# A change to a kernel

A Trainium2 kernel in raw Bass. Each change is traced through the code before it is run; then its result is given, and at the end why.

## The inputs

From the reference program:

~~~python
D_MODEL = 1024
BATCH = 1
SEQ = 512
DEPTH = 2
N_HEADS = 4
HEAD_DIM = D_MODEL // N_HEADS
BLOCK = 128
D_FF = 2816
N_EXPERTS = 8
TOP_K = 2
D_FF_EXPERT = D_FF // 4
PLE_DIM = 256
N_A = DEPTH // 2
N_B = DEPTH - N_A
N_DENSE = (DEPTH + 1) // 2
N_MOE = DEPTH // 2
DEEPNORM_ALPHA = (2.0 * DEPTH) ** 0.25
DEEPNORM_BETA = (8.0 * DEPTH) ** -0.25
FORGET_BIAS_INIT = 2.0
LN_EPS = 1e-5
kernel_name = "yoco_stickbreak_fox_moe_deepnorm"
_drawn_inputs = setup_inputs
def setup_inputs(seed: int = 0) -> dict:
    key = jax.random.key(seed)
    ks = jax.random.split(key, 20)
    d = D_MODEL
    f32 = jnp.float32
    sd = d ** -0.5
    beta = DEEPNORM_BETA
    nrm = lambda k, shape: jax.random.normal(k, shape, f32)
    x = nrm(ks[0], (BATCH, SEQ, d))
    p = nrm(ks[1], (DEPTH, BATCH, SEQ, PLE_DIM))
    qkv_col_scale = jnp.concatenate([jnp.ones((2 * d,), f32), jnp.full((d,), beta, f32)])
    a_w_qkv = nrm(ks[2], (N_A, d, 3 * d)) * sd * qkv_col_scale
    a_w_o = nrm(ks[3], (N_A, d, d)) * sd * beta
    kvf_col_scale = jnp.concatenate([jnp.ones((d,), f32), jnp.full((d,), beta, f32),
                                     jnp.ones((N_HEADS,), f32)])
    kvf_w = nrm(ks[4], (d, 2 * d + N_HEADS)) * sd * kvf_col_scale
    kvf_b_f = FORGET_BIAS_INIT + 0.1 * nrm(ks[5], (N_HEADS,))
    b_w_q = nrm(ks[6], (N_B, d, d)) * sd
    b_w_o = nrm(ks[7], (N_B, d, d)) * sd * beta
    ffn_w_gu = nrm(ks[8], (N_DENSE, d, 2 * D_FF)) * sd
    ffn_w_down = nrm(ks[9], (N_DENSE, D_FF, d)) * (D_FF ** -0.5) * beta
    moe_w_router = nrm(ks[10], (N_MOE, d, N_EXPERTS)) * sd
    moe_w_gu = nrm(ks[11], (N_MOE, N_EXPERTS, d, 2 * D_FF_EXPERT)) * sd
    moe_w_down = nrm(ks[12], (N_MOE, N_EXPERTS, D_FF_EXPERT, d)) * (D_FF_EXPERT ** -0.5) * beta
    ple_w_proj = nrm(ks[13], (DEPTH, PLE_DIM, d)) * (PLE_DIM ** -0.5) * beta
    ple_w_gate = nrm(ks[14], (DEPTH, d, d)) * sd
    ln_g = 1.0 + 0.02 * nrm(ks[15], (DEPTH, 2, d))
    ln_b = 0.02 * nrm(ks[16], (DEPTH, 2, d))
    return {"x": x, "p": p, "a_w_qkv": a_w_qkv, "a_w_o": a_w_o,
            "kvf_w": kvf_w, "kvf_b_f": kvf_b_f, "b_w_q": b_w_q, "b_w_o": b_w_o,
            "ffn_w_gu": ffn_w_gu, "ffn_w_down": ffn_w_down,
            "moe_w_router": moe_w_router, "moe_w_gu": moe_w_gu, "moe_w_down": moe_w_down,
            "ple_w_proj": ple_w_proj, "ple_w_gate": ple_w_gate,
            "ln_g": ln_g, "ln_b": ln_b}
def setup_inputs(seed=0):
    import zlib
    import numpy as np
    out = dict(_drawn_inputs(seed))
    spreads = {}
    factors = {'kvf_b_f': 64.0}
    for name, (base, spread) in spreads.items():
        noise = np.random.default_rng([zlib.crc32(name.encode()), seed]).standard_normal(out[name].shape)
        drawn = base * np.exp(spread * noise) if base else spread * noise
        out[name] = jnp.asarray(drawn.astype(out[name].dtype))
    for name, factor in factors.items():
        out[name] = (out[name] * factor).astype(out[name].dtype)
    return out
~~~

## The kernel

This version passes the check below. Parts that the changes do not touch are left out, as marked.

~~~python
from contextlib import ExitStack
import concourse.bass as bass
from concourse import mybir
F32 = mybir.dt.float32
R32 = mybir.dt.float32r
U32 = mybir.dt.uint32
I32 = mybir.dt.int32
ACT = mybir.ActivationFunctionType
ALU = mybir.AluOpType
AX = mybir.AxisListType
P = 128
SEQ = 512
D = 1024
KD = D // P
TT = SEQ // P
H = 4
DH = D // H
DT = DH // P
FF = 2816
KF = FF // P
NE = 8
FE = 704
FC = (3 * P, FE - 3 * P)
KE = -(-FE // P)
FE_LAST = FE - (KE - 1) * P
PD = 256
KP = PD // P
# ... lines 28 to 32 left out
BIG = 3e38
RAW = 4
SPLIT = 2
DEEP = 4
CH = 1536
WID = [SEQ - n * P for n in range(TT)]
OFF = [sum(WID[:n]) for n in range(TT)]
TRI = sum(WID)
# ... lines 41 to 46 left out
BASE, SIZE, COUNT, NEXT_SIZE = {}, {}, {}, {}
_at = 0
for _n, (_name, _count, _size) in enumerate(PHASES):
    BASE[_name], SIZE[_name], COUNT[_name] = _at, _size, _count
# ... lines 51 to 74 left out
    return 2 + t if half == 0 and n <= 2 else 4 + t
def share(t, n):
    return 1 if t < n - 1 else TT - n + 1
# ... lines 78 to 89 stand in the diff
    if name in EARLY and isinstance(q, int) and RAW * q + j < BASE[name] + 2:
        return [j + 2] if j == 0 else []
    return [j + 1]
def quads(eng, name, step, peel=False):
    first, rounds = BASE[name] // RAW, COUNT[name] // RAW
    start = 1 if name in EARLY else 0
# ... lines 96 to 108 left out
def build(nc, x, p, a_w_qkv, a_w_o, kvf_w, kvf_b_f, b_w_q, b_w_o, ffn_w_gu, ffn_w_down,
          moe_w_router, moe_w_gu, moe_w_down, ple_w_proj, ple_w_gate, ln_g, ln_b, out):
    with ExitStack() as ctx:
        base = (nc.sbuf_base + 63) // 64 * 64
        place = [base]
        def at(name, shape, dt, offset):
            return nc.alloc_sbuf_tensor_at(name, shape, dt, offset=offset)
        def sb(name, shape, dt=F32):
            n = 4
            for s in shape[1:]:
                n *= s
            t = at(name, shape, dt, place[0])
            place[0] += (n + 31) // 32 * 32
            return t
        def sem(name):
            return ctx.enter_context(nc.semaphore(name))
        x_exact = sb("x_exact", [P, KD, SEQ])
        work0 = place[0]
        x_hi = sb("x_hi", [P, KD, SEQ], R32)
        x_lo = sb("x_lo", [P, KD, SEQ], R32)
        raw = [sb(f"raw{i}", [P, CH]) for i in range(RAW)]
        w_hi = [sb(f"w_hi{i}", [P, CH], R32) for i in range(SPLIT)]
        w_lo = [sb(f"w_lo{i}", [P, CH], R32) for i in range(SPLIT)]
        ident = sb("ident", [P, P])
        ones = sb("ones", [P, P])
# ... lines 134 to 137 left out
        cum = sb("cum", [P, P])
        keep = sb("keep", [P, P])
        floor_a = sb("floor_a", [P, P])
        clip_b = sb("clip_b", [P, P])
        ln_rows = sb("ln_rows", [64, P])
        ln_cols = sb("ln_cols", [P, 64])
# ... lines 144 to 159 stand in the diff
        logits = sb("logits", [P, TT, NE])
        top = sb("top", [P, TT, NE])
        top_at = sb("top_at", [P, TT, NE], U32)
# ... lines 163 to 178 left out
        G = (place[0] + 63) // 64 * 64
        KB = 1024
# ... lines 181 to 183 left out
        q_hi = at("q_hi", [P, KD, SEQ], R32, G)
        q_lo = at("q_lo", [P, KD, SEQ], R32, G + 16 * KB)
        k_hi = at("k_hi", [P, KD, SEQ], R32, G + 32 * KB)
        k_lo = at("k_lo", [P, KD, SEQ], R32, G + 48 * KB)
        v_hi = at("v_hi", [P, TT, D], R32, G + 64 * KB)
        v_lo = at("v_lo", [P, TT, D], R32, G + 80 * KB)
# ... lines 190 to 226 left out
        raw_mem = work0 + 32 * KB
# ... lines 228 to 231 left out
        gate_lo = w_lo + [at(f"gate_lo{i}", [P, 2 * 512], R32, raw_mem + 6 * i * KB) for i in range(RAW)]
        wk = lambda name, shape, dt, o: at(name, shape, dt, work0 + o)
        ln_a = wk("ln_a", [P, TRI], F32, 0)
        sp = wk("sp", [P, TRI], F32, 5 * KB)
        sp_hi = wk("sp_hi", [P, TRI], R32, 10 * KB)
        sp_lo = wk("sp_lo", [P, TRI], R32, 15 * KB)
# ... lines 238 to 248 stand in the diff
        x_dram = nc.dram_tensor("x_dram", (SEQ, D), F32, kind="Internal").ap()
        y_dram = nc.dram_tensor("y_dram", (2 * SEQ + P, D), F32, kind="Internal").ap()
        raw_loaded = [sem(f"raw_loaded{i}") for i in range(RAW)]
        last_loaded = [sem(f"last_loaded{i}") for i in range(2)]
        small_loaded = sem("small_loaded")
# ... lines 254 to 260 left out
        chunk_done = sem("chunk_done")
        drained = sem("drained")
# ... lines 263 to 267 left out
        turned = sem("turned")
# ... lines 269 to 298 left out
        mixed = sem("mixed")
        mix_hi = sem("mix_hi")
        mix_lo = sem("mix_lo")
        f_done = sem("f_done")
        f_turned = sem("f_turned")
# ... lines 304 to 315 stand in the diff
        w_turned = sem("w_turned")
        wt_hi_ready = sem("wt_hi_ready")
        wt_ready = sem("wt_ready")
# ... lines 319 to 378 left out
        def _(sp_eng):
# ... lines 380 to 412 left out
            def load_small():
                sp_eng.dma_start(w_f[:, :, :], cols(kvf_w, 2 * D, H)).then_inc(small_loaded, 16)
                sp_eng.dma_start(w_r[:, :, :], cols(moe_w_router[0], 0, NE)).then_inc(small_loaded, 16)
# ... lines 416 to 422 stand in the diff
                    load_q(q, i, j, last)
            quads(sp_eng, "q0", q0_step)
            load_small()
            load_p(0)
            quads(sp_eng, "k0", from_cols(a_w_qkv[0], D))
            quads(sp_eng, "v0", v_step(a_w_qkv[0], 2 * D))
            quads(sp_eng, "o0", from_cols(a_w_o[0], 0))
            quads(sp_eng, "gu", gu_step)
# ... lines 431 to 441 stand in the diff
                if c < RAW:
                    sp_eng.wait_ge(lo_ready, L0 - RAW + c + 1)
                e, c = (e, c - RAW) if c >= RAW else (e - 1, c + 12 - RAW)
# ... lines 445 to 448 left out
            with experts(nc, sp_eng) as e:
                for c in range(8):
                    half, up, kh = c // 4, c // 2 % 2, c % 2
                    col = up * FE + half * FC[0]
                    src = moe_w_gu[0][bass.ds(e, 1), kh * 4 * P:(kh + 1) * 4 * P, col:col + FC[half]]
                    raw_free(e, c)
                    sp_eng.dma_start(flat(c % RAW, 4, FC[half]), src.rearrange("e (k p) n -> p (e k) n", p=P)
                                     ).then_inc(raw_loaded[c % RAW], 16)
                for c in range(4):
                    full, r0, col = (3, 2)[c % 2], c % 2 * 3 * P, c // 2 * 512
                    raw_free(e, 8 + c)
                    src = moe_w_down[0][bass.ds(e, 1), r0:r0 + full * P, col:col + 512]
                    sp_eng.dma_start(flat(c, 3, 512)[:, 0:full, :], src.rearrange("e (k p) n -> p (e k) n", p=P)
                                     ).then_inc(raw_loaded[c], 16)
                    if c % 2:
                        src = moe_w_down[0][bass.ds(e, 1), (KE - 1) * P:FE, col:col + 512]
                        sp_eng.dma_start(raw[c][0:FE_LAST, 1024:1536], src.rearrange("e p n -> (e p) n")
                                         ).then_inc(last_loaded[c // 2], 16)
            def gate1_step(q, i, j, last):
# ... lines 468 to 470 left out
                else:
                    sp_eng.wait_ge(lo_ready, L0 + 8 * NE + max(c - RAW, c - RAW + (c < RAW + 2)))
# ... lines 473 to 480 left out
            for t in range(TT):
                sp_eng.dma_start(y_one[:, t, :], y_dram[t * P:(t + 1) * P, :]).then_inc(y_first_loaded[t], 16)
                sp_eng.dma_start(y_two[:, t, :], y_dram[SEQ + t * P:SEQ + (t + 1) * P, :]).then_inc(y_loaded[t], 16)
            for t in range(TT):
                for h in range(2):
                    f = slice(h * 512, (h + 1) * 512)
                    sp_eng.wait_ge(out_ready, 2 * t + h + 1)
                    sp_eng.dma_start(out.rearrange("b (t p) d -> (b p) t d", p=P)[:, t, f], y_one[:, t, f]).then_inc(out_stored, 16)
            sp_eng.wait_ge(out_stored, 16 * 2 * TT)
# ... lines 490 to 496 stand in the diff
            pool.wait_ge(built, 1)
            cuts = [(ident, ALU.not_equal, 1.0, 1, -1),
                    (neg_incl_f, ALU.is_ge, 0.0, 1, -1),
                    (cum, ALU.is_ge, 0.0, -1, 1),
# ... lines 501 to 503 left out
            for t, op, fill, mult, step in cuts:
                pool.affine_select(out=t[:, :], in_=t[:, :], pattern=[[step, P]], compare_op=op, fill=fill,
                                   base=0, channel_multiplier=mult).then_inc(built, 1)
# ... lines 507 to 570 left out
        def _(pe):
            def mm3(o, s_hi, s_lo, m_hi, m_lo, start, stop):
                pe.matmul(o, s_hi, m_hi, start=start, stop=False, skip_group_check=True)
                pe.matmul(o, s_hi, m_lo, start=False, stop=False, skip_group_check=True)
                return pe.matmul(o, s_lo, m_hi, start=False, stop=stop, skip_group_check=True)
            def weights(q, j):
                pe.wait_ge(lo_ready, 4 * q + j + 1)
# ... lines 578 to 585 left out
                else:
                    pe.wait_ge(lo_ready, others_count(e, c))
# ... lines 588 to 594 stand in the diff
                            return
                        weights(q, 1)
                        free_of(DRAINED[name])
                        if name == "gate0":
                            pe.wait_ge(proj_out, 1)
                        for k in range(KD + LAG):
                            if k < KD:
                                pe.wait_ge(turned_lo if name == "q0" else x_ready, arriving + k + 1)
                            for c, kk in ((0, k), (1, k - LAG)):
                                if 0 <= kk < KD:
                                    w = slice(kk * P, (kk + 1) * P)
                                    mm = mm3(bank[c][:, :], w_hi[c][:, w], w_lo[c][:, w], m_hi[:, kk, :], m_lo[:, kk, :],
                                             kk == 0, kk == KD - 1)
                                    if kk == KD - 1:
                                        mm.then_inc(chunk_done, 1)
                        return
                    weights(q, j)
                    if name == "gate0" and i == 0 and j == 2:
                        pe.wait_ge(proj_out, 2)
                    if not isinstance(i, int) or i or ahead:
                        free_of(DRAINED[name] + 4 * i + j - 3)
                    elif j == 0:
                        free_of(DRAINED[name])
                    for k in range(KD):
                        w = slice(k * P, (k + 1) * P)
# ... lines 620 to 626 stand in the diff
                    if j % 2 == 0:
                        free_of(DRAINED[name] + (0 if i == 0 and j == 0 else 4 * i + j - 2))
                    for t in range(TT):
                        for k in range(4):
                            w, kk = slice(k * 256, (k + 1) * 256), j % 2 * 4 + k
                            mm = mm3(bank[j // 2 * 4 + t][:, 0:256], x_hi[:, kk, t * P:(t + 1) * P],
                                     x_lo[:, kk, t * P:(t + 1) * P], w_hi[j % 2][:, w], w_lo[j % 2][:, w],
                                     kk == 0, kk == KD - 1)
                    mm.then_inc(chunk_done, 1)
                quads(pe, name, step)
            def mean(n, k):
                name, per = (("o0", 1), ("down", 2), ("o1", 1))[n]
                pe.wait_ge(drained, DRAINED[name] + per * (k + 1))
# ... lines 640 to 648 left out
            def turn_p(layer):
                pe.wait_ge(p_loaded, 16 * (layer + 1))
                for k in range(KP):
                    for t in range(TT):
                        mm = pe.transpose(bank[6 + k][:, t * P:(t + 1) * P], p_tok[:, t, k * P:(k + 1) * P], ident[:, :])
                    mm.then_inc(turned, 1)
# ... lines 655 to 686 left out
            tiles("q0", x_hi, x_lo, arriving=0)
            tiles("k0", x_hi, x_lo, ahead=1)
# ... lines 689 to 736 left out
            tiles("gu", x_hi, x_lo, arriving=0)
            def down_step(q, i, j, last):
# ... lines 739 to 741 left out
                for k in range(KF // 2):
                    w, kk = slice(k * P, (k + 1) * P), j % 2 * (KF // 2) + k
                    mm = mm3(bank[j // 2][:, :], w_hi[j % 2][:, w], w_lo[j % 2][:, w], h_hi[:, kk, :], h_lo[:, kk, :],
                             kk == 0, kk == KF - 1)
                mm.then_inc(chunk_done, 1)
            pe.wait_ge(drained, DRAINED["down"])
# ... lines 748 to 753 left out
            tiles("gate0", x_hi, x_lo, arriving=KD)
            tiles("q1", x_hi, x_lo, arriving=2 * KD)
            pe.wait_ge(small_loaded, 48)
            pe.wait_ge(embedded, KD)
# ... lines 758 to 804 stand in the diff
                pe.wait_ge(wt_ready, TT * (h + 1))
                pe.wait_ge(mix_lo, KD + DT * h)
# ... lines 807 to 823 stand in the diff
            for k in range(KD):
                mean(2, k)
# ... lines 826 to 885 left out
            q0 = BASE["moe"] // RAW
            def first_half(t, c, e):
                half, up, kh = c // 4, c // 2 % 2, c % 2
                for k in range(4):
                    w, kk = slice(k * FC[half], (k + 1) * FC[half]), kh * 4 + k
# ... lines 891 to 894 left out
            def second_half(t, c):
                for k in range(3):
                    kk = c % 2 * 3 + k
# ... lines 898 to 983 left out
        def _(act):
            def split_hi(q, j, n, last64=None):
                act.wait_ge(raw_loaded[j], 16 * (q + 1))
                if not isinstance(q, int) or 4 * q + j >= SPLIT:
                    act.wait_ge(chunk_done, 4 * q + j - 1)
                if last64 is None:
                    act.copy(w_hi[j % 2][:, 0:n], raw[j][:, 0:n]).then_inc(hi_ready, 1)
                else:
                    act.wait_ge(last_loaded[j // 2], last64)
                    act.copy(w_hi[j % 2][:, 0:1024], raw[j][:, 0:1024])
                    act.copy(w_hi[j % 2][0:FE_LAST, 1024:1536], raw[j][0:FE_LAST, 1024:1536]).then_inc(hi_ready, 1)
            def second_early(name):
                split_hi(BASE[name] // RAW, 1, SIZE[name])
            def ahead(name, q, j, last):
                n = NEXT_SIZE[name] if last else SIZE[name]
                for c in ahead_of(name, j, q) if n else []:
                    split_hi(q + c // RAW, c % RAW, n)
            def deep_ahead(q, i, j):
                if 4 * i + j + DEEP - 1 < COUNT["gate1"]:
                    c = 4 * q + j + DEEP - 1
# ... lines 1004 to 1015 stand in the diff
                    if j % 2 == 0:
                        return
                    act.wait_ge(chunk_done, 4 * q + j + 1)
                    g = 2 * i + j // 2
                    for t in range(TT):
                        op = act.copy(v_hi[:, t, g * 256:(g + 1) * 256], bank[j // 2 * 4 + t][:, 0:256])
                    op.then_inc(out_hi, 2)
                quads(act, name, step, peel=True)
            def sum_hi(n, k):
                act.wait_ge(summed, KD * n + k + 1)
                act.copy(x_hi[:, k, :], x_exact[:, k, :]).then_inc(y_hi_ready, 1)
# ... lines 1027 to 1034 left out
            def project_out(j):
                act.wait_ge(chunk_done, BASE["proj0"] + j + 1)
# ... lines 1037 to 1100 left out
            tiles_hi("q0", q_hi, SCALE)
            tiles_hi("k0", k_hi)
            values_hi("v0")
            def mix_high(h):
                for d in range(DT):
                    act.wait_ge(mixed, DT * h + d + 1)
                    act.copy(q_hi[:, DT * (h % H) + d, :], bank[6 + d][:, :]).then_inc(mix_hi, 1)
            act.preload_act_table_set("natural_log_exp_and_others")
            act.wait_ge(drained, DRAINED["o0"])
            for h in range(H):
                for g, group in enumerate(((3, 2, 1), (0,))):
                    lo, hi = OFF[group[-1]], OFF[group[0]] + WID[group[0]]
# ... lines 1113 to 1119 left out
                    act.activation(ln_a[:, lo:hi], ln_a[:, lo:hi], ACT.Exp, scale=-1.0).then_inc(exped, 1)
                    act.wait_ge(exped, 2 * h + g + 1)
                    act.activation(ln_a[:, lo:hi], ln_a[:, lo:hi], ACT.Ln, bias=1.0).then_inc(logged, 1)
                for g, (lo, hi) in enumerate(((OFF[1], TRI), (0, OFF[1]))):
                    act.wait_ge(sp_ready, 2 * h + g + 1)
                    act.copy(sp_hi[:, lo:hi], sp[:, lo:hi]).then_inc(sp_hi_ready, 1)
# ... lines 1126 to 1136 left out
            def gu_step(q, i, j, last):
# ... lines 1138 to 1141 left out
                act.wait_ge(chunk_done, 4 * q + j + 1)
                act.activation(h_tmp[j // 2][:, :], bank[j - 1][:, :], ACT.Silu).then_inc(gated, 1)
                act.wait_ge(hidden, m + 1)
                act.copy(h_hi[:, m, :], h_tmp[j // 2][:, :]).then_inc(out_hi, 2)
            quads(act, "gu", gu_step, peel=True)
            residual_hi("down", 1)
            turned_p(0)
# ... lines 1149 to 1188 stand in the diff
                act.wait_ge(rows_turned, t + 1)
                act.copy(x_rows[:, t, 0:512], bank[t % 2 * 2][:, :])
                act.copy(x_rows[:, t, 512:1024], bank[t % 2 * 2 + 1][:, :]).then_inc(rows_copied, 1)
# ... lines 1192 to 1194 left out
            act.activation(g_exp[:, :], g_diff[:, :], ACT.Exp).then_inc(gate_exp, 1)
            turned_p(1)
            quads(act, "proj1", lambda q, i, j, last: ahead("proj1", q, j, last))
            q0 = BASE["moe"] // RAW
# ... lines 1199 to 1273 left out
            def spread(t):
                act.wait_ge(centre_ready, t + 1)
                act.activation(x_back[:, t, :], y_two[:, t, :], ACT.Square, bias=row_stats[:, 1, t:t + 1],
                               accum_out=row_stats[:, 2, t:t + 1]).then_inc(spread_ready, 1)
# ... lines 1278 to 1312 left out
        def _(dve):
            def minus(dst, a, b):
                return dve.tensor_tensor(dst, a, b, ALU.subtract)
            def split_lo(q, j, n, last64=False):
                dve.wait_ge(hi_ready, 4 * q + j + 1)
                if last64:
                    minus(w_lo[j % 2][:, 0:1024], raw[j][:, 0:1024], w_hi[j % 2][:, 0:1024].bitcast(F32))
                    minus(w_lo[j % 2][0:FE_LAST, 1024:1536], raw[j][0:FE_LAST, 1024:1536],
                          w_hi[j % 2][0:FE_LAST, 1024:1536].bitcast(F32)).then_inc(lo_ready, 1)
                else:
                    minus(w_lo[j % 2][:, 0:n], raw[j][:, 0:n], w_hi[j % 2][:, 0:n].bitcast(F32)).then_inc(lo_ready, 1)
            def second_early(name):
                split_lo(BASE[name] // RAW, 1, SIZE[name])
            def ahead(name, q, j, last):
# ... lines 1327 to 1329 left out
            def deep_ahead(q, i, j):
                if 4 * i + j + DEEP - 1 < COUNT["gate1"]:
                    c, n = 4 * q + j + DEEP - 1, SIZE["gate1"]
                    dve.wait_ge(hi_ready, c + 1)
                    minus(w_lo[c % DEEP][:, 0:n], raw[c % RAW][:, 0:n], w_hi[c % DEEP][:, 0:n].bitcast(F32)
                          ).then_inc(lo_ready, 1)
# ... lines 1336 to 1347 stand in the diff
                    if j % 2 == 0:
                        return
                    g = 2 * i + j // 2
                    c = slice(g * 256, (g + 1) * 256)
                    dve.wait_ge(out_hi, OUT_HI[name] + 2 * (g + 1))
                    for t in range(TT):
                        op = low(v_lo[:, t, c], bank[j // 2 * 4 + t][:, 0:256], v_hi[:, t, c])
                    op.then_inc(drained, 2)
                quads(dve, name, step, peel=True)
            def sum_exact(k, psum):
                dve.scalar_tensor_tensor(out=x_exact[:, k, :], in0=x_exact[:, k, :], scalar=ALPHA, in1=psum,
                                         op0=ALU.mult, op1=ALU.add).then_inc(summed, 1)
# ... lines 1360 to 1365 left out
            def residual(name, n):
                def step(q, i, j, last):
                    ahead(name, q, j, last)
                    if name != "down":
                        dve.wait_ge(chunk_done, 4 * q + j + 1)
                        add_residual(n, 4 * i + j, bank[j][:, :]).then_inc(drained, 1)
                    elif j % 2:
                        dve.wait_ge(chunk_done, 4 * q + j + 1)
                        add_residual(n, 2 * i + j // 2, bank[j // 2][:, :]).then_inc(drained, 2)
                quads(dve, name, step, peel=True)
            def norm(n):
# ... lines 1377 to 1389 left out
                def scale(k):
# ... lines 1391 to 1457 left out
            tiles_lo("q0", q_hi, q_lo, SCALE)
            tiles_lo("k0", k_hi, k_lo)
# ... lines 1460 to 1465 left out
            for h in range(H):
                for g, group in enumerate(((3, 2, 1), (0,))):
                    lo, hi = OFF[group[-1]], OFF[group[0]] + WID[group[0]]
# ... lines 1469 to 1484 left out
                for g, n in enumerate(reversed(range(TT))):
                    dve.wait_ge(tail_done, TT * h + g + 1)
                    dve.tensor_tensor(a_diag[:, n, :], bank[n][:, 0:P], floor_a[:, :], ALU.min).then_inc(diag_cut, 1)
                if h:
                    dve.wait_ge(mixed, DT * h)
                for g, (lo, hi) in enumerate(((OFF[1], TRI), (0, OFF[1]))):
                    dve.wait_ge(a_ready, TT * h + (TT - 1, TT)[g])
                    dve.tensor_copy(a_hi[:, lo:hi], ln_a[:, lo:hi]).then_inc(a_hi_ready, 1)
                    dve.wait_ge(a_hi_ready, 2 * h + g + 1)
                    minus(a_lo[:, lo:hi], ln_a[:, lo:hi], a_hi[:, lo:hi].bitcast(F32)).then_inc(a_lo_ready, 1)
# ... lines 1495 to 1497 left out
            def gu_step(q, i, j, last):
# ... lines 1499 to 1503 left out
                dve.tensor_tensor(t[:, :], t[:, :], bank[j][:, :], ALU.mult).then_inc(hidden, 1)
                dve.wait_ge(out_hi, OUT_HI["gu"] + 2 * (m + 1))
                minus(h_lo[:, m, :], t[:, :], h_hi[:, m, :].bitcast(F32)).then_inc(drained, 2)
            quads(dve, "gu", gu_step, peel=True)
            residual("down", 1)
            turned_p(0)
            norm(1)
            gate(0)
# ... lines 1512 to 1571 stand in the diff
            dve.wait_ge(router_done, 1)
            dve.tensor_copy(logits_e[:, :], bank[5][0:NE, :]).then_inc(route_step, 1)
# ... lines 1574 to 1580 left out
            minus(g_diff[:, :], top[:, :, 1], top[:, :, 0]).then_inc(route_step, 1)
# ... lines 1582 to 1592 left out
            dve.tensor_tensor(sel_any[:, :, :], sel[:, 0, :, :], sel[:, 1, :, :], ALU.add).then_inc(route_step, 1)
# ... lines 1594 to 1653 left out
            q0 = BASE["moe"] // RAW
# ... lines 1655 to 1787 left out
~~~

## The check

Each version is built for the chip and then run in the instruction-level simulator with its race detector on. The run must end, and the outputs must be finite and agree with the reference within bounds. A version can fail by a data race, a semaphore race, a deadlock, NaN or inf, wrong values, a read of memory that it has not written, or a refusal by the build. The simulator fills memory that was never written with NaN and refuses most reads of bytes that still belong to an earlier tile. The race detector takes semaphore waits and drains, with what follows from them, as order. Queue order serves between TensorE's matmuls and transposes, except in the row-tile case below; on another engine it does not order a compute instruction's write after an earlier compute instruction's read, whatever the distance. It also counts as data races, when nothing orders them, two engines on one PSUM bank and 32-partition quadrant, reads included; two matmuls from different row tiles of one tiling mode into one bank and quadrant; and two Pool instructions in which different Q7 cores both read or both write the same 16 partitions, the cores being counted from each operand's start partition. A wait on an engine's compute instruction covers its earlier compute instructions. Most reads of SBUF or PSUM bytes last written under another tensor's name are refused, padding included.

## Change 1, to the kernel above

~~~diff
--- before.py
+++ after.py
@@ -78,12 +78,12 @@
 DRAINED, _n = {}, 0
 for _name in ("q0", "k0", "v0", "o0", "gu", "down", "proj0", "gate0", "q1", "k1", "v1", "o1", "proj1", "turn", "gate1"):
     DRAINED[_name] = _n
-    _n += 0 if _name == "proj0" else COUNT.get(_name, KD)
+    _n += 0 if _name in ("proj0", "v1") else COUNT.get(_name, KD)
 OUT_HI, _n = {}, 0
-for _name in ("q0", "k0", "v0", "gu", "q1", "k1", "v1"):
+for _name in ("q0", "k0", "v0", "gu", "q1", "k1"):
     OUT_HI[_name] = _n
     _n += COUNT[_name]
-EARLY = ("q0", "gu", "gate0", "q1")
+EARLY = ("q0", "gu", "gate0", "q1", "o1")
 LAG = 3
 GATED = {"gu": 0, "gate0": KF, "gate1": KF + KD}
 def ahead_of(name, j, q):
@@ -144,16 +144,16 @@
         w_f = sb("w_f", [P, KD, H])
         w_r = sb("w_r", [P, KD, NE])
         b_f = sb("b_f", [P, H])
+        zb = at("zb", [P, TRI], F32, place[0])
         g_row = at("g_row", [P, D], F32, place[0])
         p_tok = sb("p_tok", [P, TT, PD])
         f_row = at("f_row", [H, SEQ], F32, place[0])
         b_row = at("b_row", [P, D], F32, place[0])
         h_tmp = [sb(f"h_tmp{i}", [P, SEQ]) for i in range(2)]
         eps = sb("eps", [P, 1])
-        log_f = sb("log_f", [P, TT, H])
+        head_rows = sb("head_rows", [P, H])
         f_abs = sb("f_abs", [P, TT, H])
         f_pre = sb("f_pre", [P, TT, H])
-        c_col = sb("c_col", [P, TT, H])
         neg_max = sb("neg_max", [P, TT])
         row_sum = sb("row_sum", [P, TT])
         row_inv = sb("row_inv", [P, TT])
@@ -238,11 +238,14 @@
         a_hi = wk("a_hi", [P, TRI], R32, 20 * KB)
         a_lo = wk("a_lo", [P, TRI], R32, 25 * KB)
         a_diag = wk("a_diag", [P, TT, P], F32, 30 * KB)
-        zb = wk("zb", [P, TRI], F32, 0)
-        wt_hi = wk("wt_hi", [P, TT, SEQ], R32, 5 * KB)
-        wt_lo = wk("wt_lo", [P, TT, SEQ], R32, 13 * KB)
-        c_row = wk("c_row", [P, H, SEQ], F32, 21 * KB)
-        c_diag = wk("c_diag", [P, TT, P], F32, 29 * KB)
+        wt = at("wt", [P, 4, KD, SEQ], R32, G)
+        tail = [raw_mem + (6 * i + 4) * KB for i in range(RAW + 2 * SPLIT)]
+        t_side = at("t_side", [P, SEQ], R32, tail[0])
+        s_all = at("s_all", [P, SEQ], F32, tail[1])
+        log_f = at("log_f", [P, TT, P], F32, tail[2])
+        turn_r = at("turn_r", [P, P], R32, tail[3])
+        mask_r = at("mask_r", [P, P], R32, tail[3] + 512)
+        s_side = [at(f"s_side{h}", [P, SEQ], R32, tail[RAW + h]) for h in range(H)]
         WB = [(m + 1) * P for m in range(TT)]
         OB = [sum(WB[:m]) for m in range(TT)]
         bank = [ctx.enter_context(nc.psum_tensor(f"bank{i}", [P, 512], F32)) for i in range(8)]
@@ -304,12 +307,12 @@
         f_step = sem("f_step")
         f_act = sem("f_act")
         c_done = sem("c_done")
-        c_copied = sem("c_copied")
-        diag_ready = sem("diag_ready")
-        row_done = sem("row_done")
-        row_copied = sem("row_copied")
+        sides_ready = sem("sides_ready")
+        side_step = sem("side_step")
+        v_hi_ready = sem("v_hi_ready")
+        v_ready = sem("v_ready")
         z2_done = sem("z2_done")
-        z2_step = sem("z2_step")
+        max_ready = sem("max_ready")
         e_ready = sem("e_ready")
         inv_ready = sem("inv_ready")
         w_ready = sem("w_ready")
@@ -416,7 +419,7 @@
                 sp_eng.dma_start(b_f[:, :], kvf_b_f.rearrange("(a h) -> a h", a=1).to_broadcast([P, H])).then_inc(small_loaded, 16)
             def load_p(layer):
                 if layer:
-                    sp_eng.wait_ge(turned, KD + KP + 1)
+                    sp_eng.wait_ge(w_turned, TT * H)
                 sp_eng.dma_start(p_tok[:, :, :], p[layer].rearrange("b (t p) d -> (b p) t d", p=P)).then_inc(p_loaded, 16)
             def q0_step(q, i, j, last):
                 if 4 * i + j >= 2:
@@ -431,11 +434,11 @@
             quads(sp_eng, "down", down_step)
             quads(sp_eng, "proj0", from_cols(ple_w_proj[0], 0, KP, 256))
             quads(sp_eng, "gate0", from_cols(ple_w_gate[0], 0))
-            load_p(1)
             quads(sp_eng, "q1", from_cols(b_w_q[0], 0))
             quads(sp_eng, "k1", from_cols(kvf_w, 0))
             quads(sp_eng, "v1", v_step(kvf_w, D))
             quads(sp_eng, "o1", from_cols(b_w_o[0], 0))
+            load_p(1)
             quads(sp_eng, "proj1", from_cols(ple_w_proj[1], 0, KP, 256))
             q0 = BASE["moe"] // RAW
             def raw_free(e, c):
@@ -490,7 +493,7 @@
         @block.gpsimd
         def _(pool):
             fills = [(ident, 0.0), (ones, 1.0), (mean_f, 1.0 / D), (neg_incl_f, -1.0), (cum, 1.0), (keep, 1.0),
-                     (floor_a, 0.0), (clip_b, BIG)]
+                     (floor_a, 0.0), (clip_b, 0.0)]
             for t, v in fills:
                 last = pool.memset(t[:, :], v)
             last.then_inc(built, 1)
@@ -588,7 +591,7 @@
             def free_of(value):
                 if not isinstance(value, int) or value > 0:
                     pe.wait_ge(drained, value)
-            def tiles(name, m_hi, m_lo, ahead=0, slots=SPLIT, arriving=None):
+            def tiles(name, m_hi, m_lo, ahead=0, slots=SPLIT, arriving=None, between={}):
                 def step(q, i, j, last):
                     if arriving is not None and isinstance(i, int) and i == 0 and j < 2:
                         if j:
@@ -620,7 +623,20 @@
                         mm = mm3(bank[j][:, :], w_hi[j % slots][:, w], w_lo[j % slots][:, w], m_hi[:, k, :], m_lo[:, k, :],
                                  k == 0, k == KD - 1)
                     mm.then_inc(chunk_done, 1)
+                    if isinstance(i, int) and 4 * i + j in between:
+                        between[4 * i + j]()
                 quads(pe, name, step)
+            def value_chunk(c):
+                weights(BASE["v1"] // RAW + c // RAW, c % RAW)
+                if c and c % 2 == 0:
+                    pe.wait_ge(v_ready, 2 * (c // 2))
+                for t in range(TT):
+                    for k in range(4):
+                        w, kk = slice(k * 256, (k + 1) * 256), c % 2 * 4 + k
+                        mm = mm3(bank[4 + t // 2][:, t % 2 * 256:(t % 2 + 1) * 256], x_hi[:, kk, t * P:(t + 1) * P],
+                                 x_lo[:, kk, t * P:(t + 1) * P], w_hi[c % 2][:, w], w_lo[c % 2][:, w],
+                                 kk == 0 and t % 2 == 0, kk == KD - 1)
+                mm.then_inc(chunk_done, 1)
             def values(name):
                 def step(q, i, j, last):
                     weights(q, j)
@@ -758,47 +774,39 @@
             for k in range(KD):
                 mm = pe.matmul(bank[4][0:H, :], w_f[:, k, :], x_exact[:, k, :], start=k == 0, stop=k == KD - 1)
             mm.then_inc(f_done, 1)
-            tiles("k1", x_hi, x_lo, ahead=1)
-            pe.wait_ge(f_step, 1)
-            for t in range(TT):
-                mm = pe.transpose(bank[5][:, t * H:(t + 1) * H], f_row[:, t * P:(t + 1) * P], ident[0:H, 0:H])
-            mm.then_inc(f_turned, 1)
-            pe.wait_ge(f_step, 2)
-            values("v1")
-            pe.wait_ge(drained, DRAINED["o1"] - 2)
-            pe.wait_ge(f_step, 4)
-            for t in range(TT):
-                for m in range(t + 1):
-                    mm = pe.matmul(bank[0][:, t * H:(t + 1) * H], (cum if m == t else ones)[:, :], log_f[:, m, :],
-                                   start=m == 0, stop=m == t)
-            mm.then_inc(c_done, 1)
-            def gate_rows():
-                for h in range(H):
-                    pe.wait_ge(diag_ready, h + 1)
-                    if h >= 2:
-                        pe.wait_ge(row_copied, h - 1)
-                    for t in range(TT):
-                        mm = pe.matmul(bank[4 + h % 2][:, t * P:(t + 1) * P], ones[:, :], c_diag[:, t, :], start=True, stop=True)
-                    mm.then_inc(row_done, 1)
+            def turn_f():
+                pe.wait_ge(f_step, 1)
+                for t in range(TT):
+                    mm = pe.transpose(bank[5][:, t * H:(t + 1) * H], f_row[:, t * P:(t + 1) * P], ident[0:H, 0:H])
+                mm.then_inc(f_turned, 1)
+            def add_gates():
+                pe.wait_ge(f_step, 4)
+                for t in range(TT):
+                    for m in range(t + 1):
+                        mm = pe.matmul(bank[6][:, t * P:(t + 1) * P], log_f[:, m, :], (cum if m == t else ones)[:, :],
+                                       start=m == 0, stop=m == t)
+                mm.then_inc(c_done, 1)
+            tiles("k1", x_hi, x_lo, ahead=1, between={0: turn_f, 3: add_gates})
             def scores_b(h):
+                pe.wait_ge(sides_ready, h + 1)
                 for m in range(TT):
                     if h:
-                        pe.wait_ge(z2_step, 3 * (TT * (h - 1) + m) + 1)
+                        pe.wait_ge(wt_ready, TT * (h - 1) + m + 1)
+                    else:
+                        pe.wait_ge(drained, DRAINED["k1"] + 4 + m + 1)
                     for d in range(DT):
                         f = DT * h + d
-                        mm = mm3(bank[m][:, 0:WB[m]], q_hi[:, f, m * P:(m + 1) * P], q_lo[:, f, m * P:(m + 1) * P],
-                                 k_hi[:, f, 0:WB[m]], k_lo[:, f, 0:WB[m]], d == 0, d == DT - 1)
-                    mm.then_inc(z2_done, 1)
+                        mm3(bank[m][:, 0:WB[m]], q_hi[:, f, m * P:(m + 1) * P], q_lo[:, f, m * P:(m + 1) * P],
+                            k_hi[:, f, 0:WB[m]], k_lo[:, f, 0:WB[m]], d == 0, False)
+                    pe.matmul(bank[m][:, 0:WB[m]], t_side[:, m * P:(m + 1) * P], s_side[h][:, 0:WB[m]],
+                              start=False, stop=False, skip_group_check=True)
+                    pe.matmul(bank[m][:, m * P:WB[m]], turn_r[:, :], mask_r[:, :],
+                              start=False, stop=True, skip_group_check=True).then_inc(z2_done, 1)
             def turn_b(h):
                 for m in range(TT):
-                    s = TT * h + m
-                    pe.wait_ge(w_ready, s + 1)
-                    if s >= 2:
-                        pe.wait_ge(wt_ready, s - 1)
-                    else:
-                        pe.wait_ge(row_copied, H)
+                    pe.wait_ge(w_ready, TT * h + m + 1)
                     for n in range(m + 1):
-                        mm = pe.transpose(bank[4 + m % 2][:, n * P:(n + 1) * P],
+                        mm = pe.transpose(bank[m][:, n * P:(n + 1) * P],
                                           zb[:, OB[m] + n * P:OB[m] + (n + 1) * P], ident[:, :])
                     mm.then_inc(w_turned, 1)
             def mix_b(h):
@@ -807,17 +815,18 @@
                 for d in range(DT):
                     c = slice(h * DH + d * P, h * DH + (d + 1) * P)
                     for n in range(TT):
-                        mm = mm3(bank[6 + d][:, n * P:], v_hi[:, n, c], v_lo[:, n, c], wt_hi[:, n, n * P:], wt_lo[:, n, n * P:],
-                                 n == 0, n == TT - 1)
-                    mm.then_inc(mixed, 1)
-            pe.wait_ge(c_copied, 1)
+                        if d == 0 and n % 2 == 0:
+                            pe.wait_ge(v_ready, 2 * h + n // 2 + 1)
+                        mm = mm3(bank[6 + d][:, n * P:], v_hi[:, n, c], v_lo[:, n, c], wt[:, n, DT * h, n * P:],
+                                 wt[:, n, DT * h + 1, n * P:], n == 0, n == TT - 1)
+                mm.then_inc(mixed, DT)
             scores_b(0)
-            pe.wait_ge(drained, DRAINED["o1"])
-            gate_rows()
             for h in range(H):
+                value_chunk(2 * h)
+                turn_b(h)
+                value_chunk(2 * h + 1)
                 if h + 1 < H:
                     scores_b(h + 1)
-                turn_b(h)
                 mix_b(h)
             pe.wait_ge(mix_lo, 2 * KD)
             tiles("o1", q_hi, q_lo)
@@ -1004,12 +1013,22 @@
                     act.wait_ge(raw_loaded[c % RAW], 16 * (c // RAW + 1))
                     act.wait_ge(chunk_done, c + 1 - DEEP)
                     act.copy(w_hi[c % DEEP][:, 0:SIZE["gate1"]], raw[c % RAW][:, 0:SIZE["gate1"]]).then_inc(hi_ready, 1)
-            def tiles_hi(name, dst, scale=1.0):
+            def tiles_hi(name, dst, scale=1.0, between={}):
                 def step(q, i, j, last):
                     ahead(name, q, j, last)
                     act.wait_ge(chunk_done, 4 * q + j + 1)
                     act.activation(dst[:, 4 * i + j, :], bank[j][:, :], ACT.Copy, scale=scale).then_inc(out_hi, 1)
+                    if isinstance(i, int) and 4 * i + j in between:
+                        between[4 * i + j]()
                 quads(act, name, step, peel=True)
+            def split_value(c):
+                c += BASE["v1"]
+                split_hi(c // RAW, c % RAW, SIZE["v1"])
+            def value_hi(g):
+                act.wait_ge(chunk_done, BASE["v1"] + 2 * g + 2)
+                for b in range(2):
+                    act.copy(v_hi[:, 2 * b:2 * b + 2, g * 256:(g + 1) * 256],
+                             bank[4 + b][:, :].rearrange("p (t n) -> p t n", t=2)).then_inc(v_hi_ready, 1)
             def values_hi(name):
                 def step(q, i, j, last):
                     ahead(name, q, j, last)
@@ -1149,40 +1168,41 @@
             norm(1)
             gate(0, 1)
             tiles_hi("q1", q_hi, SCALE)
-            tiles_hi("k1", k_hi)
-            act.preload_act_table_set("natural_log_exp_and_others")
-            act.wait_ge(f_step, 2)
-            act.activation(f_abs[:, :, :], f_pre[:, :, :], ACT.Abs).then_inc(f_act, 1)
-            act.wait_ge(f_act, 1)
-            act.activation(f_abs[:, :, :], f_abs[:, :, :], ACT.Exp, scale=-1.0).then_inc(f_act, 1)
-            act.wait_ge(f_act, 2)
-            act.activation(f_abs[:, :, :], f_abs[:, :, :], ACT.Ln, bias=1.0).then_inc(f_act, 1)
-            values_hi("v1")
-            act.wait_ge(drained, DRAINED["o1"])
+            def gate_logs():
+                act.preload_act_table_set("natural_log_exp_and_others")
+                act.wait_ge(f_step, 2)
+                act.activation(f_abs[:, :, :], f_pre[:, :, :], ACT.Abs).then_inc(f_act, 1)
+                act.wait_ge(f_act, 1)
+                act.activation(f_abs[:, :, :], f_abs[:, :, :], ACT.Exp, scale=-1.0).then_inc(f_act, 1)
+                act.wait_ge(f_act, 2)
+                act.activation(f_abs[:, :, :], f_abs[:, :, :], ACT.Ln, bias=1.0).then_inc(f_act, 1)
+            tiles_hi("k1", k_hi, between={1: gate_logs})
+            def exp_b(h, m):
+                act.wait_ge(max_ready, TT * h + m + 1)
+                act.activation(zb[:, OB[m]:OB[m] + WB[m]], bank[m][:, 0:WB[m]], ACT.Exp, bias=neg_max[:, m:m + 1],
+                               accum_out=row_sum[:, m:m + 1]).then_inc(e_ready, 1)
+            def turned_b(h, m):
+                act.wait_ge(w_turned, TT * h + m + 1)
+                src = bank[m][:, 0:WB[m]].rearrange("p (n t) -> p n t", t=P)
+                act.copy(wt[:, 0:m + 1, DT * h, m * P:(m + 1) * P], src).then_inc(wt_hi_ready, 1)
+            def mix_high_b(h):
+                act.wait_ge(mixed, KD + DT * (h + 1))
+                for d in range(DT):
+                    act.copy(q_hi[:, DT * h + d, :], bank[6 + d][:, :]).then_inc(mix_hi, 1)
             for h in range(H):
-                act.wait_ge(row_done, h + 1)
-                act.copy(c_row[:, h, :], bank[4 + h % 2][:, :]).then_inc(row_copied, 1)
-            def exp_b(h, m):
-                s = TT * h + m
-                act.wait_ge(z2_step, 3 * s + 3)
-                z = zb[:, OB[m]:OB[m] + WB[m]]
-                act.activation(z, z, ACT.Exp, bias=neg_max[:, m:m + 1], accum_out=row_sum[:, m:m + 1]
-                               ).then_inc(e_ready, 1)
-            def turned_b(h):
-                for m in range(TT):
-                    s = TT * h + m
-                    act.wait_ge(w_turned, s + 1)
-                    if m == 0 and h:
-                        act.wait_ge(mixed, KD + DT * h)
-                    src = bank[4 + m % 2][:, 0:WB[m]].rearrange("p (n t) -> p n t", t=P)
-                    act.copy(wt_hi[:, 0:m + 1, m * P:(m + 1) * P], src).then_inc(wt_hi_ready, 1)
-            for h in range(H):
+                if h:
+                    value_hi(h - 1)
                 for m in range(TT):
                     exp_b(h, m)
+                split_value(2 * h + 1)
                 if h:
-                    mix_high(H + h - 1)
-                turned_b(h)
-            mix_high(2 * H - 1)
+                    mix_high_b(h - 1)
+                for m in range(TT):
+                    turned_b(h, m)
+                split_value(2 * h + 2)
+            value_hi(H - 1)
+            second_early("o1")
+            mix_high_b(H - 1)
             residual_hi("o1", 2)
             norm(2)
             for t in range(TT):
@@ -1336,12 +1356,23 @@
             def low(dst, psum, hi, scale=1.0):
                 return dve.scalar_tensor_tensor(out=dst, in0=psum, scalar=scale, in1=hi.bitcast(F32),
                                                 op0=ALU.mult, op1=ALU.subtract)
-            def tiles_lo(name, hi, lo, scale=1.0):
+            def tiles_lo(name, hi, lo, scale=1.0, between={}):
                 def step(q, i, j, last):
                     ahead(name, q, j, last)
                     dve.wait_ge(out_hi, OUT_HI[name] + 4 * i + j + 1)
                     low(lo[:, 4 * i + j, :], bank[j][:, :], hi[:, 4 * i + j, :], scale).then_inc(drained, 1)
+                    if isinstance(i, int) and 4 * i + j in between:
+                        between[4 * i + j]()
                 quads(dve, name, step, peel=True)
+            def split_value(c):
+                c += BASE["v1"]
+                split_lo(c // RAW, c % RAW, SIZE["v1"])
+            def value_lo(g):
+                c = slice(g * 256, (g + 1) * 256)
+                for b in range(2):
+                    dve.wait_ge(v_hi_ready, 2 * g + b + 1)
+                    low(v_lo[:, 2 * b:2 * b + 2, c], bank[4 + b][:, :].rearrange("p (t n) -> p t n", t=2),
+                        v_hi[:, 2 * b:2 * b + 2, c]).then_inc(v_ready, 1)
             def values_lo(name):
                 def step(q, i, j, last):
                     ahead(name, q, j, last)
@@ -1512,60 +1543,72 @@
             tiles_lo("q1", q_hi, q_lo, SCALE)
             dve.wait_ge(f_done, 1)
             dve.tensor_copy(f_row[:, :], bank[4][0:H, :]).then_inc(f_step, 1)
-            tiles_lo("k1", k_hi, k_lo)
-            dve.wait_ge(f_turned, 1)
-            dve.wait_ge(small_loaded, 48)
-            for t in range(TT):
-                op = dve.tensor_tensor(f_pre[:, t, :], bank[5][:, t * H:(t + 1) * H], b_f[:, :], ALU.add)
-            op.then_inc(f_step, 1)
-            dve.wait_ge(f_act, 1)
-            dve.tensor_scalar(f_pre[:, :, :], f_pre[:, :, :], 0.0, None, ALU.min).then_inc(f_step, 1)
-            dve.wait_ge(f_step, 3)
-            dve.wait_ge(f_act, 3)
-            minus(log_f[:, :, :], f_pre[:, :, :], f_abs[:, :, :]).then_inc(f_step, 1)
-            values_lo("v1")
-            dve.wait_ge(c_done, 1)
-            dve.tensor_copy(c_col[:, :, :], bank[0][:, 0:TT * H].rearrange("p (t h) -> p t h", h=H)).then_inc(c_copied, 1)
-            dve.wait_ge(c_copied, 1)
+            def gate_sums():
+                dve.wait_ge(f_turned, 1)
+                dve.wait_ge(small_loaded, 48)
+                for t in range(TT):
+                    op = dve.tensor_tensor(f_pre[:, t, :], bank[5][:, t * H:(t + 1) * H], b_f[:, :], ALU.add)
+                op.then_inc(f_step, 1)
+                dve.memset(log_f[:, :, :], 0.0).then_inc(side_step, 1)
+                dve.tensor_reduce(head_rows[:, :], ident[:, :].rearrange("p (g r) -> p r g", g=4)[:, 0:H, :], AX.X, ALU.add)
+                dve.memset(s_all[0:64, :], 1.0)
+                for t in range(TT):
+                    dve.tensor_copy(t_side[64:128, t * P:(t + 1) * P], ones[64:128, :])
+                dve.tensor_copy(turn_r[:, :], ident[:, :])
+                dve.tensor_copy(mask_r[:, :], clip_b[:, :]).then_inc(side_step, 1)
+            def gate_lows():
+                dve.wait_ge(f_act, 1)
+                dve.tensor_scalar(f_pre[:, :, :], f_pre[:, :, :], 0.0, None, ALU.min).then_inc(f_step, 1)
+                dve.wait_ge(f_step, 3)
+                dve.wait_ge(f_act, 3)
+                dve.wait_ge(side_step, 2)
+                for g in range(4):
+                    op = minus(log_f[:, :, 32 * g:32 * g + H], f_pre[:, :, :], f_abs[:, :, :])
+                op.then_inc(f_step, 1)
+            def sides():
+                dve.wait_ge(c_done, 1)
+                c = bank[6][:, :]
+                dve.tensor_copy(t_side[0:64, :], c[0:64, :])
+                dve.tensor_copy(s_side[0][64:128, :], c[64:128, :]).then_inc(side_step, 1)
+                dve.wait_ge(side_step, 3)
+                dve.tensor_scalar(s_all[64:96, :], s_side[0][64:96, :].bitcast(F32), -1.0, None, ALU.mult)
+                dve.tensor_tensor(s_all[96:128, :], s_side[0][96:128, :].bitcast(F32), c[96:128, :], ALU.subtract)
+                low(t_side[32:64, :], c[32:64, :], t_side[32:64, :]).then_inc(side_step, 1)
+                dve.wait_ge(side_step, 4)
+                for h in range(H):
+                    dve.tensor_scalar(s_side[h][:, :], s_all[:, :], head_rows[:, h:h + 1], None, ALU.mult
+                                      ).then_inc(sides_ready, 1)
+            tiles_lo("k1", k_hi, k_lo, between={1: gate_sums, 2: gate_lows, 4: sides})
+            def max_b(h, m):
+                dve.wait_ge(z2_done, TT * h + m + 1)
+                dve.tensor_reduce(neg_max[:, m:m + 1], bank[m][:, 0:WB[m]], AX.X, ALU.max, negate=True).then_inc(max_ready, 1)
+            def weights_b(h, m):
+                s = TT * h + m
+                z = zb[:, OB[m]:OB[m] + WB[m]]
+                dve.wait_ge(e_ready, s + 1)
+                dve.reciprocal(row_inv[:, m:m + 1], row_sum[:, m:m + 1]).then_inc(inv_ready, 1)
+                dve.wait_ge(inv_ready, s + 1)
+                dve.tensor_scalar(z, z, row_inv[:, m:m + 1], None, ALU.mult).then_inc(w_ready, 1)
+            def turned_b(h, m):
+                dve.wait_ge(wt_hi_ready, TT * h + m + 1)
+                src = bank[m][:, 0:WB[m]].rearrange("p (n t) -> p n t", t=P)
+                t = slice(m * P, (m + 1) * P)
+                low(wt[:, 0:m + 1, DT * h + 1, t], src, wt[:, 0:m + 1, DT * h, t]).then_inc(wt_ready, 1)
             for h in range(H):
                 if h:
-                    dve.wait_ge(row_done, h)
-                for t in range(TT):
-                    op = dve.tensor_scalar(c_diag[:, t, :], ident[:, :], c_col[:, t, h:h + 1], None, ALU.mult)
-                op.then_inc(diag_ready, 1)
-            def scores_b(h):
+                    value_lo(h - 1)
                 for m in range(TT):
-                    s = TT * h + m
-                    z, d = zb[:, OB[m]:OB[m] + WB[m]], zb[:, OB[m] + m * P:OB[m] + WB[m]]
-                    dve.wait_ge(z2_done, s + 1)
-                    if m == 0:
-                        dve.wait_ge(row_copied, h + 1)
-                    if h:
-                        dve.wait_ge(w_turned, TT * (h - 1) + m + 1)
-                    dve.scalar_tensor_tensor(out=z, in0=bank[m][:, 0:WB[m]], scalar=c_col[:, m, h:h + 1],
-                                             in1=c_row[:, h, 0:WB[m]], op0=ALU.add, op1=ALU.subtract).then_inc(z2_step, 1)
-                    dve.wait_ge(z2_step, 3 * s + 1)
-                    dve.tensor_tensor(d, d, clip_b[:, :], ALU.min).then_inc(z2_step, 1)
-                    dve.wait_ge(z2_step, 3 * s + 2)
-                    dve.tensor_reduce(neg_max[:, m:m + 1], z, AX.X, ALU.max, negate=True).then_inc(z2_step, 1)
-            def weights_b(h):
+                    max_b(h, m)
                 for m in range(TT):
-                    s = TT * h + m
-                    z = zb[:, OB[m]:OB[m] + WB[m]]
-                    dve.wait_ge(e_ready, s + 1)
-                    dve.reciprocal(row_inv[:, m:m + 1], row_sum[:, m:m + 1]).then_inc(inv_ready, 1)
-                    dve.wait_ge(inv_ready, s + 1)
-                    dve.tensor_scalar(z, z, row_inv[:, m:m + 1], None, ALU.mult).then_inc(w_ready, 1)
-            for h in range(H):
-                scores_b(h)
+                    weights_b(h, m)
+                split_value(2 * h + 1)
                 if h:
                     mix_low(H + h - 1)
-                weights_b(h)
                 for m in range(TT):
-                    s = TT * h + m
-                    dve.wait_ge(wt_hi_ready, s + 1)
-                    src = bank[4 + m % 2][:, 0:WB[m]].rearrange("p (n t) -> p n t", t=P)
-                    low(wt_lo[:, 0:m + 1, m * P:(m + 1) * P], src, wt_hi[:, 0:m + 1, m * P:(m + 1) * P]).then_inc(wt_ready, 1)
+                    turned_b(h, m)
+                split_value(2 * h + 2)
+            value_lo(H - 1)
+            second_early("o1")
             mix_low(2 * H - 1)
             residual("o1", 2)
             norm(2)
~~~

### Trace

1. Hunks in order.
- Tables: `v1` leaves the `DRAINED` and `OUT_HI` counts; `o1` joins `EARLY`.
- SBUF: `zb` moves to the `p_tok`/`h_tmp` place; `head_rows` appears; the small `log_f` and `c_col` go.
- `wt` is laid over `q_hi..k_lo`. `t_side`, `s_all`, `log_f`, `turn_r`, `mask_r`, `s_side` go in the 2 KiB tails of `raw`/`w_hi`/`w_lo`.
- Semaphores `sides_ready`, `side_step`, `v_hi_ready`, `v_ready`, `max_ready` are new.
- SP: `load_p(1)` moves after `o1` and waits `w_turned`. Pool: `clip_b` is filled with 0.
- PE/ACT/DVE: `between` hooks in k1; value chunks in banks 4 and 5 interleaved with heads; gate sums in bank 6; bias and mask added by matmul; transposes into bank m.

2. Space and aliases. `raw`, `w_hi`, `w_lo` are 6 KiB each, and k1, v1 and o1 use 1024 floats, 4 KiB. Tails start at +4 KiB; `t_side`, `s_all`, `log_f` and each `s_side` are 2 KiB, and `turn_r` plus `mask_r` 1 KiB. Tails 4..7 hold `s_side[0..3]`. No split or load of these phases reaches them. The MoE loads of 1536 columns wait for `lo_ready` of earlier chunks, after o1 has begun, hence after the last scores. `wt` is 4*8*512*4 = 64 KiB, exactly the four q/k tensors. `zb` is 5 KiB over `p_tok` (4 KiB) and 1 KiB of `h_tmp0`/`f_row`. It fits.

3. Bias algebra. `log_f[:, :, 32*g:32*g+H]` copies each head's column into four 32-groups, the rest zeroed by the memset. `matmul(bank[6].., log_f, cum)` gives c_h(t) on row 32g+h. `t_side` rows are c_hi, c_lo, 1, 1; `s_all` rows 1, 1, -c_hi, -(c-c_hi). `head_rows` sums `ident` over g, so column h is 1 where p%32 == h. The contraction is c(t)-c(s), the old `op0=add, op1=subtract` result. All 128 rows of both operands are written: `s_all[0:64]` memset, 64:96, 96:128; `t_side[64:128]` from `ones`. No NaN row.

4. Mask. `turn_r` is identity, so row m of `mask_r` is added to query m, the orientation of the old min. The fill of `clip_b` is among the left-out cuts. The old clip needed a very negative one there; with it the sum stays finite and Exp gives 0. Does the final `stop=True` on only `m*P:WB[m]` matter? The Trainium skill, on PSUM, says `last_mm` has no observable effect, and these calls skip the group check.

5. Hooks in k1, by hand.
- PE chunk 0, then `turn_f` waits `f_step` 1, incremented by DVE after q1.
- DVE after chunk 1 runs `gate_sums`, giving `f_step` 2; ACT after chunk 1 waits that, giving `f_act` 1..3.
- DVE after chunk 2 gives `f_step` 3 and 4; PE after chunk 3 waits 4 and gives `c_done`; DVE after chunk 4 runs `sides`.
- Each ACT step's `ahead` precedes its hook, so PE chunk 2 has weights and no cycle forms.

The hooks need integer `i`: 0 on PE without peel and on ACT, and 0 and 1 on DVE. The body of `quads` is left out; with two rounds this is not decidable from the print. It remains a risk, not a finding.

6. DVE hazards in `sides`. The copies end with `side_step` 3, waited before `s_all` and `low` read them. `side_step` 4 is waited before `s_side[0]` is overwritten, and that wait covers the earlier reads. `log_f` minus waits `side_step` 2. The only two-tensor input pairs are SBUF at 96 with PSUM at 96, and PSUM at 32 with SBUF at 32: legal.

7. Banks 4, 5, 6. `value_chunk(0)` follows `scores_b(0)`, which waited `sides_ready`; this covers DVE's reads of banks 4, 5 and 6. Start is set only for `kk == 0 and t % 2 == 0`. Does t=1 then add stale data? The t=0 start clears the whole bank's bits, per the skill's PSUM page, so columns 256:512 are overwritten first and the odd chunk then adds. No second start strikes between. Chunk 2 waits `v_ready` 2, which follows ACT's and DVE's reads of both banks.

8. Banks 0–3. `scores_b(0)` waits drained k1+5..k1+8, one bank each. Transposes wait `w_ready`, after `exp_b` and `max_b` have read bank m. `scores_b(h+1)` waits `wt_ready` 4h+m+1, after both evacuations. o1 follows `mix_lo` 16.

9. `wt` over q and k. At m=2 ACT writes `wt[:, 2, 2h, 256:384]`, bytes of `k_hi` that scores for m=3 also read. Is that early? ACT ran `exp_b(h, 3)` first, which waits `max_ready`, hence `z2_done` for m=3. DVE passed `max_b(h, 3)` likewise. Head h touches feature slots 2h and 2h+1 only, so head h+1's operands survive. `mix_b` reads `n*P:` for every n; rows m >= n wrote `0:m+1`, complete under the name `wt`. `mix_high_b` rewrites `q_hi` after `mixed` 8+2(h+1), and o1 then reads bytes named `q_hi` and `q_lo`.

10. Schedule by hand.
- h=0: PE chunk 0, transposes, chunk 1, scores 1, mix 0. ACT exp, split 1 (chunks before v1 done), turned, split 2 (chunk 0 done), then `value_hi(0)`. Mix 0 waits `v_ready` 1 and 2, given at the head of DVE's h=1 trip, which needs only chunk 1. No cycle.
- h=2: `mix_high_b(1)` waits `mixed` 12, given before PE's chunk 4.
- h=3: `split_value(8)` is o1 chunk 0, the same 1024 columns, waiting chunk 6; `value_hi(3)` follows chunk 7; `second_early("o1")` splits chunk 1. Then `ahead_of` gives chunk 2 at j=0, nothing at j=1, chunk 3 at j=2. Each chunk is split once, in order. The v1 chunk 0 comes from k1's last `ahead`.

11. Small buffers. `neg_max` is rewritten after `e_ready` of the previous head. `row_sum` is rewritten after `max_ready` of the new head, a DVE instruction later than the reciprocal. `row_inv` follows `e_ready`, which follows that same `max_ready`. `zb` is rewritten after ACT waited `w_turned`. `load_p(1)` waits `w_turned` 16, exactly 4 per head, and is consumed only after o1. Its wait does not hold o1's loads, which precede it.

12. Counts. `drained` loses v1's eight increments and `DRAINED["o1"]` drops by eight with it. `mixed` gets 2 at once, after both banks. `x_hi`/`x_lo` stay intact, since nothing is laid over them in this phase any more.

13. No fault is found. The riskiest new access is ACT's write of `wt` over `k_hi`, closed by `act.wait_ge(max_ready, TT * h + m + 1)` for m=3. The remaining doubt is the unseen unrolling of `quads`, where an unfired hook would deadlock. The forecast is a pass.

Verdict before the run: it passes the check (chance of passing: 77 in 100).

### Result

The version passed the check. It also gave the right result on a Trainium2 chip.

## Why change 1 passed

A near version failed with a data race:

~~~text
PsumBankConflict: PSUM bank conflict (core 0): DVE READ(bank4) and the earlier Activation READ(bank4) both use PSUM bank 4, partitions 0-31, and nothing orders them: the earlier instruction is Activation instruction #400 and engine DVE is only synchronized with Activation instructions through #399.
Prior Instruction I-7253 : ACT TensorCopy out=[dt.float32r@v_hi_116_set+1024:[[4096, 128], [1, 256]]] in=[dt.float32@bank4_set+256:[[512, 128], [1, 256]]]  update:S[v_hi_ready]++1
[cut]
~~~

From that version to this one:

~~~diff
--- before.py
+++ after.py
@@ -630,5 +630,5 @@
                 weights(BASE["v1"] // RAW + c // RAW, c % RAW)
                 if c and c % 2 == 0:
-                    pe.wait_ge(v_ready, TT * (c // 2))
+                    pe.wait_ge(v_ready, 2 * (c // 2))
                 for t in range(TT):
                     for k in range(4):
@@ -816,6 +816,6 @@
                     c = slice(h * DH + d * P, h * DH + (d + 1) * P)
                     for n in range(TT):
-                        if d == 0:
-                            pe.wait_ge(v_ready, TT * h + n + 1)
+                        if d == 0 and n % 2 == 0:
+                            pe.wait_ge(v_ready, 2 * h + n // 2 + 1)
                         mm = mm3(bank[6 + d][:, n * P:], v_hi[:, n, c], v_lo[:, n, c], wt[:, n, DT * h, n * P:],
                                  wt[:, n, DT * h + 1, n * P:], n == 0, n == TT - 1)
@@ -1027,7 +1027,7 @@
             def value_hi(g):
                 act.wait_ge(chunk_done, BASE["v1"] + 2 * g + 2)
-                for t in range(TT):
-                    act.copy(v_hi[:, t, g * 256:(g + 1) * 256], bank[4 + t // 2][:, t % 2 * 256:(t % 2 + 1) * 256]
-                             ).then_inc(v_hi_ready, 1)
+                for b in range(2):
+                    act.copy(v_hi[:, 2 * b:2 * b + 2, g * 256:(g + 1) * 256],
+                             bank[4 + b][:, :].rearrange("p (t n) -> p t n", t=2)).then_inc(v_hi_ready, 1)
             def values_hi(name):
                 def step(q, i, j, last):
@@ -1370,8 +1370,8 @@
             def value_lo(g):
                 c = slice(g * 256, (g + 1) * 256)
-                for t in range(TT):
-                    dve.wait_ge(v_hi_ready, TT * g + t + 1)
-                    low(v_lo[:, t, c], bank[4 + t // 2][:, t % 2 * 256:(t % 2 + 1) * 256], v_hi[:, t, c]
-                        ).then_inc(v_ready, 1)
+                for b in range(2):
+                    dve.wait_ge(v_hi_ready, 2 * g + b + 1)
+                    low(v_lo[:, 2 * b:2 * b + 2, c], bank[4 + b][:, :].rearrange("p (t n) -> p t n", t=2),
+                        v_hi[:, 2 * b:2 * b + 2, c]).then_inc(v_ready, 1)
             def values_lo(name):
                 def step(q, i, j, last):
~~~

The place that could most easily break is the evacuation of a value chunk pair: banks 4 and 5 each hold two 256-column results, read first by ACT and then by DVE. The check counts two engines on one PSUM bank and quadrant as a race, reads included. The Trainium skill's PSUM page says the same of the chip, even for two reads at disjoint columns.

In the near version ACT made four copies. The message names the second for g=0: `v_hi_116_set+1024` is row t=1, and `bank4_set+256` is the upper half of bank 4. Each copy raised `v_hi_ready`, so DVE, waiting `TT * g + t + 1` = 1, could read bank 4 after t=0 while ACT's t=1 copy was still reading it. That is why DVE is synchronized only through instruction #399, while #400 reads the bank.

Here one `act.copy` per bank covers both halves, and `dve.wait_ge(v_hi_ready, 2 * g + b + 1)` passes only when ACT has finished with bank 4+b. For g=0 the waits are 1 for bank 4 and 2 for bank 5. ACT may then read bank 5 while DVE reads bank 4, which are different banks.

The trace in hindsight. Step 7 came nearest to the decisive place: it showed that TensorE refills banks 4 and 5 only after `v_ready` 2. It never asked whether ACT and DVE read one bank together inside a pair, the risk that the near version met; step 13 named the `wt` write over `k_hi` as riskiest instead. Step 4 rested on the left-out `clip_b` cut and step 5 on the left-out body of `quads`. The pass on simulator and chip settles both: the hooks fire and the mask is right.

To carry over. When two engines evacuate a PSUM bank that holds several results, check that the second engine's wait covers the first engine's last access to that whole bank, not merely the columns being read.
